# A change to a kernel

A Trainium2 kernel in Tile for eight cores. Each change is traced through the code before it is run; then its result is given, and at the end why.

## The inputs

From the reference program:

~~~python
D_MODEL = 1024
BATCH = 1
SEQ = 1024
DEPTH = 2
N_A_LAYERS = DEPTH // 2
N_B_LAYERS = DEPTH - N_A_LAYERS
M_EXPAND = 2
M_D_INNER = M_EXPAND * D_MODEL
M_HEADDIM = 64
M_HEADS = M_D_INNER // M_HEADDIM
M_GROUPS = 4
M_D_STATE = 128
M_D_CONV = 4
M_CHUNK = 128
M_CONV_DIM = M_D_INNER + 2 * M_GROUPS * M_D_STATE
M_IN_DIM = 2 * M_D_INNER + 2 * M_GROUPS * M_D_STATE + M_HEADS
SB_HEAD_DIM = 64
SB_HEADS = D_MODEL // SB_HEAD_DIM
SB_WIDTH = SB_HEADS * SB_HEAD_DIM
SB_BLOCK = 128
EPS = 1e-6
kernel_name = 'yoco_mamba2_stickbreaking_adaln'
_drawn_inputs = setup_float32
def setup_float32(seed: int = 0) -> dict:
    key = jax.random.key(0)
    ks = jax.random.split(key, 24)
    f32 = jnp.float32
    def nrm(k, shape, fan_in, mult=1.0):
        return jax.random.normal(k, shape, f32) * (mult * fan_in ** -0.5)
    def gain(k, shape):
        return 1.0 + 0.05 * jax.random.normal(k, shape, f32)
    def small(k, shape):
        return 0.01 * jax.random.normal(k, shape, f32)
    x = jax.random.normal(ks[0], (BATCH, SEQ, D_MODEL), f32)
    c = jax.random.normal(ks[1], (BATCH, D_MODEL), f32)
    ada_w = nrm(ks[2], (DEPTH, D_MODEL, 3 * D_MODEL), D_MODEL, 0.5)
    ada_b = small(ks[3], (DEPTH, 3 * D_MODEL))
    norm_g = gain(ks[4], (DEPTH, D_MODEL))
    m_in_w = nrm(ks[5], (N_A_LAYERS, D_MODEL, M_IN_DIM), D_MODEL)
    m_conv_w = nrm(ks[6], (N_A_LAYERS, M_D_CONV, M_CONV_DIM), M_D_CONV)
    m_conv_b = small(ks[7], (N_A_LAYERS, M_CONV_DIM))
    dt0 = jnp.exp(jax.random.uniform(ks[8], (N_A_LAYERS, M_HEADS), f32,
                                     np.log(1e-3).astype(np.float32), np.log(1e-1).astype(np.float32)))
    m_dt_bias = dt0 + jnp.log(-jnp.expm1(-dt0))
    m_a_log = jnp.log(jax.random.uniform(ks[9], (N_A_LAYERS, M_HEADS), f32, 1.0, 16.0))
    m_d = 1.0 + 0.1 * jax.random.normal(ks[10], (N_A_LAYERS, M_HEADS), f32)
    m_norm_g = gain(ks[11], (N_A_LAYERS, M_D_INNER))
    m_out_w = nrm(ks[12], (N_A_LAYERS, M_D_INNER, D_MODEL), M_D_INNER)
    kv_ada_w = nrm(ks[13], (D_MODEL, 2 * D_MODEL), D_MODEL, 0.5)
    kv_ada_b = small(ks[14], (2 * D_MODEL,))
    kv_norm_g = gain(ks[15], (D_MODEL,))
    kv_w = nrm(ks[16], (D_MODEL, 2 * SB_WIDTH), D_MODEL)
    sb_in_w = nrm(ks[17], (N_B_LAYERS, D_MODEL, 2 * SB_WIDTH), D_MODEL)
    sb_out_w = nrm(ks[18], (N_B_LAYERS, SB_WIDTH, D_MODEL), SB_WIDTH)
    final_g = gain(ks[19], (D_MODEL,))
    return {'x': x, 'c': c, 'ada_w': ada_w, 'ada_b': ada_b, 'norm_g': norm_g,
            'm_in_w': m_in_w, 'm_conv_w': m_conv_w, 'm_conv_b': m_conv_b,
            'm_dt_bias': m_dt_bias, 'm_a_log': m_a_log, 'm_d': m_d,
            'm_norm_g': m_norm_g, 'm_out_w': m_out_w,
            'kv_ada_w': kv_ada_w, 'kv_ada_b': kv_ada_b, 'kv_norm_g': kv_norm_g, 'kv_w': kv_w,
            'sb_in_w': sb_in_w, 'sb_out_w': sb_out_w, 'final_g': final_g}
def setup_float32(seed=0):
    import zlib
    import numpy as np
    out = dict(_drawn_inputs(seed))
    spreads = {}
    factors = {'ada_b': 4.536,
     'm_conv_b': 8.0,
     'm_d': 2.99,
     'm_norm_g': 3.998,
     'kv_ada_b': 8.0,
     'kv_norm_g': 7.829}
    for name, (base, spread) in spreads.items():
        noise = np.random.default_rng([zlib.crc32(name.encode()), seed]).standard_normal(out[name].shape)
        drawn = base * np.exp(spread * noise) if base else spread * noise
        out[name] = __import__('jax').numpy.asarray(drawn.astype(out[name].dtype))
    for name, factor in factors.items():
        out[name] = (out[name] * factor).astype(out[name].dtype)
    return out
def setup_inputs():
    return {k: jnp.asarray(v).astype(jnp.bfloat16) for k, v in setup_float32(0).items()}
~~~

## The kernel

This version passes the check below.

~~~python
import itertools
from contextlib import ExitStack
import concourse.bass as bass
from concourse import mybir
from concourse.libnrt import PhysicalAddress
from concourse.replica_groups import get_dma_mask_from_physical, logical_to_physical_core_id
BF = mybir.dt.bfloat16
F32 = mybir.dt.float32
F16 = mybir.dt.float16
ACT = mybir.ActivationFunctionType
ALU = mybir.AluOpType
GROUPS = [list(range(8))]
EPS = 1e-6
NLE = "natural_log_exp_and_others"
SILU = "silu_and_others"
SPLUS = "softplus"
def input_shard_spec():
    eight = ("core_a", "core_b", "hbm")
    return {
        "c": (None, eight),
        "ada_w": (None, eight, None),
        "kv_ada_w": (eight, None),
    }
def kernel(tc, ins, outs):
    with tc.manual_schedule(engines={mybir.EngineType.Activation}):
        body(tc, ins, outs)
def interleave(*gens):
    live = [[g, n] for g, n in gens]
    while live:
        for item in list(live):
            for _ in range(item[1]):
                try:
                    next(item[0])
                except StopIteration:
                    live.remove(item)
                    break
def run(g):
    for _ in g:
        pass
def body(tc, ins, outs):
    nc = tc.nc
    out = outs[0]
    pid = nc.partition_id()
    grp = pid // 2
    V, S, P, T = nc.vector, nc.scalar, nc.gpsimd, nc.tensor
    es = ExitStack()
    with es:
        cst = es.enter_context(tc.sbuf_pool(name="cst", bufs=1))
        ps = es.enter_context(tc.psum_pool(name="ps", bufs=1))
        esa = ExitStack()
        pa = esa.enter_context(tc.sbuf_pool(name="pa", bufs=1))
        def psum(shape, dt=F32, tag="mm"):
            return ps.tile(shape, dt, tag=tag, bufs={"mm": 3, "pac": 2, "aux": 1, "tr": 2}[tag], name=tag)
        def sb(shape, dt=BF, name=None, pool=None):
            return (pool or cst).tile(shape, dt, name=name)
        def tt(o, a, b, op, eng=None):
            return (eng or V).tensor_tensor(out=o, in0=a, in1=b, op=op)
        def act(o, i, f, **kw):
            return S.activation(out=o, in_=i, func=f, **kw)
        def mm(o, l, r, st, sp, **kw):
            return T.matmul(o, l, r, start=st, stop=sp, **kw)
        def exchange(dst, src, nm, repeat=None, rearrange=None):
            with tc.collective(replica_groups=GROUPS, shared_outs=[dst], sems=1, stream=nm) as cc:
                (s,) = cc.sems
                inc = cc.remote_dma_broadcast_einops(dst, src, remote_sem=s, repeat=repeat, rearrange=rearrange)
                cc.wait_inc(s, inc, acquire=[dst])
        def gather_on_rank0(dst, src, nm):
            with tc.collective(replica_groups=GROUPS, shared_outs=[dst], sems=1, stream=nm) as cc:
                (sem,) = cc.sems
                for arm in tc.SwitchCoreId([mybir.EngineType.Pool]):
                    rank = arm.logical % 8
                    phys = [logical_to_physical_core_id(arm.logical - rank + r, arm.node_id_4) for r in range(8)]
                    to = PhysicalAddress.from_phys(phys[0], node_id=arm.node_id_4)
                    masks = [get_dma_mask_from_physical(p, phys[0]) for p in phys]
                    cc.remote_dma(dst[:, rank, :], src, remote_sem=sem, pid=to.pnc, routing_id=to.rid, dma_engine_mask=masks[rank])
                    if rank == 0:
                        cc.wait_inc(sem, sum(bin(m).count("1") for m in masks), acquire=[dst])
        pe = esa.enter_context(tc.sbuf_pool(name="pe", bufs=1))
        ccol = sb([128, 1], BF, "ccol")
        xnat = sb([128, 1024], BF, "xnat", pe)
        adaA = sb([128, 2048], BF, "adaA", pe)
        adaB = sb([128, 6144], BF, "adaB", pa)
        prm = [sb([64, 128], BF, f"prm{i}", pe) for i in range(2)]
        S.dma_start(out=ccol[:], in_=ins["c"].rearrange("a p -> p a"))
        nc.sync.dma_start(out=adaA[:], in_=ins["ada_w"][0, :, 0:2048])
        for q in range(2):
            nc.sync.dma_start(out=xnat[64 * q:64 * q + 64, :], in_=ins["x"][0][bass.ds(pid * 64 + 512 * q, 64), :])
        nc.sync.dma_start(out=prm[0][0:48, :], in_=ins["ada_b"].rearrange("l (a p) -> (l a) p", p=128))
        nc.sync.dma_start(out=prm[0][48:64, :], in_=ins["norm_g"].rearrange("l (a p) -> (l a) p", p=128))
        cwr = ins["m_conv_w"][0]
        conv_cols = [pid * 256, pid * 256 + 128, grp * 128 + 2048, grp * 128 + 2560]
        rows = [
            (0, ins["kv_ada_b"].rearrange("(a p) -> a p", p=128), 16),
            (16, ins["kv_norm_g"].rearrange("(a p) -> a p", p=128), 8),
            (24, ins["m_norm_g"].rearrange("l (a p) -> (l a) p", p=128), 16),
            (40, ins["final_g"].rearrange("(a p) -> a p", p=128), 8),
        ] + [(48 + 4 * i, cwr[:, bass.ds(c0, 128)], 4) for i, c0 in enumerate(conv_cols)]
        mw = ins["m_in_w"][0].rearrange("(k p) n -> p k n", p=128)
        wBCD = pa.tile([128, 8, 260], BF, name="wBCD")
        wX = pa.tile([128, 8, 256], BF, name="wX")
        wZ = pa.tile([128, 8, 256], BF, name="wZ")
        nc.sync.dma_start(out=wBCD[:, :, 0:128], in_=mw[:, :, bass.ds(grp * 128 + 4096, 128)])
        for r0, src, n in rows:
            nc.sync.dma_start(out=prm[1][r0:r0 + n, :], in_=src)
        nc.sync.dma_start(out=wBCD[:, :, 256:260], in_=mw[:, :, bass.ds(pid * 4 + 5120, 4)])
        cb = sb([128, 4], BF, "cb")
        nc.sync.dma_start(out=cb[:, 0:2], in_=ins["m_conv_b"][0][bass.ds(pid * 256, 256)].rearrange("(c p) -> p c", p=128))
        for c in range(2):
            nc.sync.dma_start(out=cb[:, 2 + c:3 + c], in_=ins["m_conv_b"][:, bass.ds(grp * 128 + 2048 + 512 * c, 128)].rearrange("a p -> p a"))
        hp3 = sb([128, 3, 4], BF, "hp3")
        for i, n in enumerate(["m_dt_bias", "m_a_log", "m_d"]):
            nc.sync.dma_start(out=hp3[:, i, :], in_=ins[n][0:1, bass.ds(pid * 4, 4)].broadcast_to([128, 4]))
        load_late = lambda: (
            nc.sync.dma_start(out=wBCD[:, :, 128:256], in_=mw[:, :, bass.ds(grp * 128 + 4608, 128)]),
            nc.sync.dma_start(out=wX[:], in_=mw[:, :, bass.ds(pid * 256 + 2048, 256)]),
        )
        dtb, alog, dsk = hp3[:, 0, :], hp3[:, 1, :], hp3[:, 2, :]
        ident = sb([128, 128], BF, "ident")
        ones = sb([128, 128], BF, "ones")
        nones = sb([128, 128], F16, "nones")
        smask = sb([128, 128], BF, "smask")
        o1024 = sb([128, 128], BF, "o1024")
        o512 = sb([128, 128], BF, "o512")
        triU = sb([128, 128], BF, "triU")
        ntriI = sb([128, 128], F16, "ntriI")
        epsc = sb([128, 1], F32, "epsc")
        V.memset(ones[:], 1.0)
        V.memset(nones[:], -1.0)
        V.memset(o1024[:], 1.0 / 1024)
        V.memset(o512[:], 1.0 / 512)
        V.memset(epsc[:], EPS)
        P.affine_select(out=ident[:], in_=ones[:], pattern=[[1, 128]], compare_op=ALU.is_equal, fill=0.0, base=0, channel_multiplier=-1)
        P.affine_select(out=triU[:], in_=ones[:], pattern=[[1, 128]], compare_op=ALU.is_ge, fill=0.0, base=0, channel_multiplier=-1)
        ntriU = sb([128, 128], BF, "ntriU")
        P.affine_select(out=ntriU[:], in_=nones[:], pattern=[[1, 128]], compare_op=ALU.is_ge, fill=0.0, base=0, channel_multiplier=-1)
        P.affine_select(out=ntriI[:], in_=nones[:], pattern=[[-1, 128]], compare_op=ALU.is_ge, fill=0.0, base=0, channel_multiplier=1)
        P.memset(smask[:], 0.0)
        P.affine_select(out=smask[:], in_=smask[:], pattern=[[1, 128]], compare_op=ALU.is_gt, fill=-1e30, base=0, channel_multiplier=-1)
        nmask = sb([128, 4, 128], BF, "nmask")
        P.memset(nmask[:], 0.0)
        P.affine_select(out=nmask[:], in_=nmask[:], pattern=[[0, 4], [1, 128]], compare_op=ALU.is_ge, fill=-1e30, base=0, channel_multiplier=-1)
        S.preload_act_table_set(SILU)
        cact = sb([128, 1], BF, "cact")
        act(cact[:], ccol[:], ACT.Silu)
        S.preload_act_table_set(NLE)
        vec = sb([128, 64], F32, "vec")
        pcol = sb([128, 128], F32, "pcol")
        recs = {}
        def ada_part(src, lo, n, nm):
            pt = psum([128, n], F32, "pac")
            for i in range(n):
                mm(pt[:, i:i + 1], src[:, i * 128:(i + 1) * 128], cact[:], True, True)
            part = sb([128, n], F32, "part" + nm)
            V.tensor_copy(out=part[:], in_=pt[:])
            rec = recs[nm] = sb([128, 8, n], F32, "rec" + nm)
            exchange(rec[:], part[:], "ada" + nm, repeat="R p f -> S p R f")
            if nm == "a":
                V.tensor_copy(out=wBCD[0:1, 0, 128:129], in_=part[0:1, 0:1])
                V.tensor_copy(out=wX[0:1, 0, 0:1], in_=part[0:1, 0:1])
                load_late()
            V.tensor_reduce(out=vec[:, lo:lo + n], in_=rec[:].rearrange("p r f -> p f r"), axis=mybir.AxisListType.X, op=ALU.add)
            tt(vec[:, lo:lo + n], vec[:, lo:lo + n], pcol[:, lo:lo + n], ALU.add)
        def warm(n, src):
            pw = psum([128, 512], tag="pac")
            for _ in range(n):
                mm(pw[:], ident[:], src, True, True)
        def mk_gs(scale_lo, g_lo, nm):
            t = sb([128, 8], F32, "gs" + nm)
            V.scalar_tensor_tensor(out=t[:], in0=vec[:, scale_lo:scale_lo + 8], scalar=1.0, in1=pcol[:, g_lo:g_lo + 8], op0=ALU.add, op1=ALU.mult)
            return t
        xT = sb([128, 2, 8, 64], BF, "xT")
        px = psum([128, 8, 128], BF, "aux")
        for j in range(8):
            T.transpose(px[:, j, :], xnat[:, j * 128:(j + 1) * 128], ident[:])
        for q in range(2):
            V.tensor_copy(out=xT[:, q], in_=px[:, :, 64 * q:64 * q + 64])
        def norm_T(src, pool, nm):
            sq = pool.tile([128, 8, 64], BF, name="sq" + nm)
            tt(sq[:], src, src, ALU.mult)
            pm = psum([128, 64], F32, "aux")
            for j in range(8):
                mm(pm[:], o1024[:], sq[:, j, :], j == 0, j == 7)
            r = pool.tile([128, 64], F32, name="r" + nm)
            act(r[:], pm[:], ACT.Ln, bias=epsc[:])
            act(r[:], r[:], ACT.Exp, scale=-0.5)
            return r
        def bc8(r):
            return r[:].unsqueeze(1).broadcast_to([128, 8, 64])
        def gather_T(src, dst, nm):
            for j in range(0, 8, 4):
                exchange(dst[j // 4][:], src[:, j:j + 4, :], f"g{nm}{j}", repeat="R p j t -> S p j R t")
        hA = [[cst.tile([128, 4, 8, 64], BF, name=f"hA{q}{i}") for i in range(2)] for q in range(2)]
        xn = [sb([128, 8, 64], BF, f"xn{q}") for q in range(2)]
        pp = psum([128, 2, 64], BF, "tr")
        T.transpose(pp[:, 0, :], prm[0][:], ident[0:64, 0:64])
        V.tensor_copy(out=pcol[:, 0:48], in_=pp[:, 0, 0:48])
        V.tensor_copy(out=pcol[:, 64:80], in_=pp[:, 0, 48:64])
        for q in range(2):
            r = norm_T(xT[:, q], cst, f"x{q}")
            tt(xn[q][:], xT[:, q], bc8(r), ALU.mult)
        with tc.high_priority():
            ada_part(adaA, 0, 16, "a")
            gsA = mk_gs(8, 64, "A")
            for q in range(2):
                for j in range(8):
                    if j % 2:
                        act(xn[q][:, j, :], xn[q][:, j, :], ACT.Identity, scale=gsA[:, j:j + 1], bias=vec[:, j:j + 1])
                    else:
                        V.tensor_scalar(out=xn[q][:, j, :], in0=xn[q][:, j, :], scalar1=gsA[:, j:j + 1], scalar2=vec[:, j:j + 1], op0=ALU.mult, op1=ALU.add)
                gather_T(xn[q], hA[q], f"x{q}")
        warm(5, xn[0][:].rearrange("p j t -> p (j t)"))
        V.tensor_copy(out=wZ[0:1, 0, 0:1], in_=xn[1][0:1, 7, 0:1])
        nc.sync.dma_start(out=wZ[:], in_=mw[:, :, bass.ds(pid * 256, 256)])
        pp2 = psum([128, 64], BF, "tr")
        T.transpose(pp2[:], prm[1][:], ident[0:64, 0:64])
        V.tensor_copy(out=pcol[:, 48:64], in_=pp2[:, 0:16])
        V.tensor_copy(out=pcol[:, 80:128], in_=pp2[:, 16:64])
        cwf = pcol[:, 112:128].rearrange("p (i j) -> p i j", i=4)
        def cols(h, k, t0, n):
            return h[k // 4][:, k % 4, t0 // 64:(t0 + n) // 64, :].rearrange("p a t -> p (a t)")
        def gated(t, ap):
            P.tensor_copy(out=t[0:1, 0, 0:1], in_=ap)
        wO = pa.tile([128, 16, 1024], BF, name="wO")
        wK = sb([128, 8, 128], BF, "wK")
        wV = sb([128, 8, 128], BF, "wV")
        wQ = sb([128, 8, 128], BF, "wQ")
        wG = sb([128, 8, 128], BF, "wG")
        wF = sb([128, 8, 1024], BF, "wF")
        kvw = ins["kv_w"].rearrange("(k p) n -> p k n", p=128)
        sbw = ins["sb_in_w"][0].rearrange("(k p) n -> p k n", p=128)
        adaB6 = adaB[:].rearrange("p (a b) -> p a b", a=6)
        def mk_shift(lo, nm):
            t = sb([128, 8], BF, "sh" + nm)
            V.tensor_copy(out=t[:], in_=vec[:, lo:lo + 8])
            return t
        def scaled(w, gs):
            for k in range(8):
                V.tensor_scalar(out=w[:, k, :], in0=w[:, k, :], scalar1=gs[:, k:k + 1], scalar2=None, op0=ALU.mult)
        def col_bias(pt, w, c0, sh):
            for k in range(8):
                mm(pt, w[:, k, c0:c0 + 128], sh[:, k:k + 1], k == 0, k == 7)
        def row_bias(pt, w, c0, n, sh):
            for k in range(8):
                mm(pt, sh[:, k:k + 1].broadcast_to([128, 128]), w[:, k, c0:c0 + n], k == 0, k == 7)
        dbias = sb([128, 4], F32, "dbias")
        V.tensor_copy(out=dbias[:], in_=dtb)
        aneg = sb([128, 4], F32, "aneg")
        act(aneg[:], alog, ACT.Exp)
        V.tensor_scalar(out=aneg[:], in0=aneg[:], scalar1=-1.0, scalar2=None, op0=ALU.mult)
        diagD = sb([128, 2, 128], BF, "diagD")
        for ct in range(2):
            tt(diagD[:, ct, :].rearrange("p (e f) -> p e f", e=2), ident[:].rearrange("p (e f) -> p e f", e=2),
               dsk[:, 2 * ct:2 * ct + 2].unsqueeze(2).broadcast_to([128, 2, 64]), ALU.mult, eng=P)
        cdiag = sb([128, 2, 4, 128], BF, "cdiag")
        for c in (0, 1):
            tt(cdiag[:, c], ident[:].unsqueeze(1).broadcast_to([128, 4, 128]),
               cwf[:, c, :].unsqueeze(2).broadcast_to([128, 4, 128]), ALU.mult, eng=P)
        mng = sb([128, 16], BF, "mng")
        V.tensor_copy(out=mng[:], in_=pcol[:, 88:104])
        cbf = sb([128, 4], F32, "cbf")
        V.tensor_copy(out=cbf[:], in_=cb[:])
        tmp = esa.enter_context(tc.sbuf_pool(name="tmp", bufs=2, reuse_waits="tile"))
        dt = sb([128, 8, 4], F32, "dt")
        am = sb([128, 8, 4], BF, "am")
        acn = sb([128, 8, 4], F32, "acn")
        wend = sb([128, 8, 4], F32, "wend")
        dec = sb([128, 8, 4], F32, "dec")
        eac = sb([128, 8, 4], F32, "eac")
        def dt_stage(q):
            b = [128, 4, 4]
            cs = slice(4 * q, 4 * q + 4)
            pdt = psum(b, F32, "aux")
            for c in range(4):
                for k in range(8):
                    mm(pdt[:, c, :], cols(hA[q], k, c * 128, 128), wBCD[:, k, 256:260], k == 0, k == 7)
            raw = tmp.tile(b, F32, name="raw")
            tt(raw[:], pdt[:], dbias[:].unsqueeze(1).broadcast_to(b), ALU.add)
            yield
            ax = tmp.tile(b, F32, name="ax")
            act(ax[:], raw[:], ACT.Abs)
            act(ax[:], ax[:], ACT.Exp, scale=-1.0)
            act(ax[:], ax[:], ACT.Ln, bias=1.0)
            yield
            V.scalar_tensor_tensor(out=dt[:, cs], in0=raw[:], scalar=0.0, in1=ax[:], op0=ALU.max, op1=ALU.add)
            tt(am[:, cs], dt[:, cs], aneg[:].unsqueeze(1).broadcast_to(b), ALU.mult)
            pac = psum([128, 2, 4, 4], F32, "aux")
            mm(pac[:, 0], triU[:], am[:, cs], True, True)
            mm(pac[:, 1], ones[:], am[:, cs], True, True)
            V.tensor_scalar(out=acn[:, cs], in0=pac[:, 0], scalar1=-1.0, scalar2=None, op0=ALU.mult)
            tt(wend[:, cs], pac[:, 1], acn[:, cs], ALU.add)
            yield
            act(wend[:, cs], wend[:, cs], ACT.Exp)
            act(dec[:, cs], pac[:, 1], ACT.Exp)
            act(eac[:, cs], acn[:, cs], ACT.Exp, scale=-1.0)
        u = [pa.tile([128, 1028], BF, name=f"u{i}") for i in range(4)]
        for i in range(4):
            V.memset(u[i][:, 0:3], 0.0)
        xbc = [pa.tile([128, 1024], BF, name=f"xbc{i}") for i in range(4)]
        sz = pa.tile([128, 8, 256], BF, name="sz")
        wsel = {0: (wX, 0), 1: (wX, 128), 2: (wBCD, 0), 3: (wBCD, 128)}
        conv_pe = {(1, 0), (1, 1)}
        accs = {}
        def inproj_xbc(q, order=(2, 3, 0, 1)):
            for i in order:
                w, c0 = wsel[i]
                pt = psum([128, 512])
                for k in range(8):
                    mm(pt[:], w[:, k, c0:c0 + 128], cols(hA[q], k, 0, 512), k == 0, k == 7)
                o = 3 + 512 * q
                S.copy(u[i][:, o:o + 512], pt[:])
                if (q, i) not in conv_pe:
                    if q:
                        acc = adaB[:, 1024 * (i - 2):1024 * (i - 1)].bitcast(F32)
                    else:
                        acc = tmp.tile([128, 512], F32, name=f"acc{i}", bufs=1)[:]
                    b = 512 * q
                    V.tensor_scalar(out=acc, in0=u[i][:, b:b + 512], scalar1=cwf[:, i, 0:1], scalar2=cbf[:, i:i + 1], op0=ALU.mult, op1=ALU.add)
                    for j in range(1, 4):
                        V.scalar_tensor_tensor(out=acc, in0=u[i][:, b + j:b + j + 512], scalar=cwf[:, i, j:j + 1], in1=acc, op0=ALU.mult, op1=ALU.add)
                    accs[q, i] = acc
                yield
        def silu_xbc(q):
            hs = slice(512 * q, 512 * q + 512)
            for i in (2, 3, 0, 1):
                if (q, i) in conv_pe:
                    pt = psum([128, 512], tag="pac")
                    for j in range(4):
                        mm(pt[:], cdiag[:, i, j, :], u[i][:, 512 * q + j:512 * q + j + 512], j == 0, j == 3)
                    act(xbc[i][:, hs], pt[:], ACT.Silu, bias=cbf[:, i:i + 1])
                else:
                    act(xbc[i][:, hs], accs[q, i], ACT.Silu)
        def z_stage(q):
            for c in range(4):
                pt = psum([128, 256])
                for k in range(8):
                    mm(pt[:], cols(hA[q], k, c * 128, 128), wZ[:, k, :], k == 0, k == 7)
                act(sz[:, 4 * q + c, :], pt[:], ACT.Silu)
        b4 = [128, 4, 128]
        yT = [pa.tile([128, 8, 2, 64], BF, name=f"yT{q}") for q in range(2)]
        state = [None, None]
        sd = {}
        def ssd_a(c):
            ts = slice(c * 128, c * 128 + 128)
            BT, CT = xbc[2][:, ts], xbc[3][:, ts]
            pac2 = psum(b4, tag="pac")
            for h in range(4):
                mm(pac2[:, h, :], am[:, c, h:h + 1].broadcast_to([128, 128]), triU[:], h == 0, False, skip_group_check=True)
            mm(pac2[:], ntriU[:], am[:, c, :].unsqueeze(2).broadcast_to(b4), False, False, skip_group_check=True)
            mm(pac2[:], ident[:], nmask[:], False, True, skip_group_check=True)
            psc = psum([128, 128], F32, "aux")
            mm(psc[:], BT, CT, True, True)
            ptr = psum([128, 3, 128], BF, "tr")
            T.transpose(ptr[:, 0, :], xbc[0][:, ts], ident[:])
            T.transpose(ptr[:, 1, :], xbc[1][:, ts], ident[:])
            T.transpose(ptr[:, 2, :], BT, ident[:])
            L = tmp.tile(b4, BF, name="L", bufs=3)
            act(L[:], pac2[:], ACT.Exp)
            sc = tmp.tile([128, 128], BF, name="sc", bufs=3)
            S.copy(sc[:], psc[:])
            xdt = tmp.tile([128, 4, 64], BF, name="xdt", bufs=4)
            tt(xdt[:], ptr[:, 0:2, :].rearrange("p a (b c) -> p (a b) c", b=2), dt[:, c, :].unsqueeze(2).broadcast_to([128, 4, 64]), ALU.mult)
            Bn = xw = None
            if c < 7:
                Bn = tmp.tile([128, 128], BF, name="Bn", bufs=3)
                S.copy(Bn[:], ptr[:, 2, :])
                xw = tmp.tile([128, 4, 64], BF, name="xw", bufs=3)
                tt(xw[:], xdt[:], wend[:, c, :].unsqueeze(2).broadcast_to([128, 4, 64]), ALU.mult, eng=P)
            sd[c] = [L, sc, xdt, Bn, xw]
        def ssd_b(c):
            L, sc, xdt, Bn, xw = sd[c]
            ts = slice(c * 128, c * 128 + 128)
            st = state[0]
            pso = psum([128, 2, 4, 64])
            if c < 7:
                mm(pso[:, 0], Bn[:], xw[:], True, c == 0, skip_group_check=True)
                if c > 0:
                    mm(pso[:, 0], ident[:], state[1][:], False, True, skip_group_check=True)
            if c > 0:
                mm(pso[:, 1], xbc[3][:, ts], st[:], True, True, skip_group_check=True)
            if c < 7:
                st2 = tmp.tile([128, 4, 64], BF, name="st", bufs=2)
                S.copy(st2[:], pso[:, 0])
                if c < 6:
                    sdc = tmp.tile([128, 4, 64], BF, name="sdc")
                    tt(sdc[:], st2[:], dec[:, c + 1, :].unsqueeze(2).broadcast_to([128, 4, 64]), ALU.mult)
                    state[1] = sdc
                state[0] = st2
            yo = None
            if c > 0:
                yo = tmp.tile([128, 4, 64], BF, name="yo")
                tt(yo[:], pso[:, 1], eac[:, c, :].unsqueeze(2).broadcast_to([128, 4, 64]), ALU.mult)
            M = tmp.tile(b4, BF, name="M")
            tt(M[:], L[:], sc[:].unsqueeze(1).broadcast_to(b4), ALU.mult)
            sd[c] = [M, xdt, yo]
        def ssd_c(c):
            M, xdt, yo = sd[c]
            ts = slice(c * 128, c * 128 + 128)
            py = psum([128, 4, 64])
            if c > 0:
                mm(py[:], ident[:], yo[:], True, False, skip_group_check=True)
            for ct in range(2):
                mm(py[:, 2 * ct:2 * ct + 2, :], xbc[ct][:, ts], diagD[:, ct, :], c == 0 and ct == 0, False, skip_group_check=True)
            for h in range(4):
                mm(py[:, h, :], M[:, h, :], xdt[:, h, :], False, h == 3, skip_group_check=True)
            yn = tmp.tile([128, 256], BF, name="yn")
            tt(yn[:], py[:].rearrange("p a b -> p (a b)"), sz[:, c, :], ALU.mult)
            sd[c] = yn
        def ssd_d(c):
            yn = sd.pop(c)
            q, cc = c // 4, c % 4
            pty = psum([128, 2, 128], BF, "tr")
            for ct in range(2):
                T.transpose(pty[:, ct, :], yn[:, ct * 128:(ct + 1) * 128], ident[:])
            S.copy(yT[q][:, 2 * cc:2 * cc + 2].rearrange("p s a t -> p a s t"), pty[:].rearrange("p a (s t) -> p a s t", s=2))
        def ssd():
            ssd_a(0)
            ssd_a(1)
            ssd_b(0)
            for c in range(8):
                if c < 7:
                    ssd_b(c + 1)
                yield
                if c < 6:
                    ssd_a(c + 2)
                yield
                ssd_c(c)
                if c > 0:
                    ssd_d(c - 1)
                yield
            ssd_d(7)
        yall = [sb([128, 8, 2, 64], BF, f"yall{q}") for q in range(2)]
        x1T = [sb([128, 8, 64], F32, f"x1T{q}") for q in range(2)]
        hB = hA
        rowx = []
        def row_stage(q):
            exchange(yall[q][:], yT[q][:], f"y{q}", rearrange="R p S a t -> S p R a t")
            yield
            ya = yall[q][:].rearrange("p (g e) a t -> p g (e a) t", g=4)
            sq = tmp.tile([128, 4, 4, 64], BF, name="ysq")
            tt(sq[:], ya, ya, ALU.mult)
            yb = tmp.tile([128, 4, 4, 64], BF, name="yb")
            tt(yb[:], ya, mng[:].rearrange("p (g e) -> p g e", g=4).unsqueeze(3).broadcast_to([128, 4, 4, 64]), ALU.mult)
            pm = psum([128, 4, 64], F32, "aux")
            for a in range(4):
                mm(pm[:], o512[:], sq[:, :, a, :], a == 0, a == 3)
            if q == 0:
                warm(5, sq[:, 0:2].rearrange("p g e t -> p (g e t)"))
            r = tmp.tile([128, 4, 64], F32, name="yr")
            act(r[:], pm[:], ACT.Ln, bias=epsc[:])
            rb = tmp.tile([128, 4, 64], BF, name="yrb")
            act(rb[:], r[:], ACT.Exp, scale=-0.5)
            tt(yb[:], yb[:], rb[:].unsqueeze(2).broadcast_to([128, 4, 4, 64]), ALU.mult)
            yield
            pos = [psum([128, 4, 64], tag="tr" if q else "mm") for _ in range(2)]
            for d in range(8):
                po = pos[d // 4][:, d % 4, :]
                for k in range(16):
                    mm(po, wO[:, k, d * 128:(d + 1) * 128], yb[:, k // 4, k % 4, :], k == 0, k == 15)
                if d % 2:
                    yield
            if q == 1:
                warm(6, rowx[0])
            for i, po in enumerate(pos):
                n = 4
                ds = slice(n * i, n * i + n)
                t = tmp.tile([128, n, 64], F32, name="x1m")
                tt(t[:], po[:], vec[:, 16 + n * i:16 + n * i + n].unsqueeze(2).broadcast_to([128, n, 64]), ALU.mult)
                tt(x1T[q][:, ds, :], t[:], xT[:, q, ds, :], ALU.add)
            yield
            r = norm_T(x1T[q][:], tmp, "y")
            xn = tmp.tile([128, 8, 64], BF, name="xn1")
            tt(xn[:], x1T[q][:], bc8(r), ALU.mult)
            rowx.append(xn[:].rearrange("p j t -> p (j t)"))
            gather_T(xn, hB[q], f"y{q}")
            yield
        def layer2_weights():
            gsK = mk_gs(56, 80, "K")
            shK = mk_shift(48, "K")
            gsQ = mk_gs(32, 72, "Q")
            shQ = mk_shift(24, "Q")
            pb2 = psum([128, 3], F32, "tr")
            for i, (w, sh) in enumerate([(wK, shK), (wQ, shQ), (wG, shQ)]):
                col_bias(pb2[:, i:i + 1], w, 0, sh)
            V.tensor_copy(out=kqb[:], in_=pb2[:])
            pvb = psum([128, 128], F32, "tr")
            row_bias(pvb[:], wV, 0, 128, shK)
            V.tensor_copy(out=vbias[:], in_=pvb[:])
            for w, gs in ((wK, gsK), (wQ, gsQ), (wV, gsK), (wG, gsQ)):
                scaled(w, gs)
            yield
        L2 = {"K": wK, "Q": wQ, "V": wV, "G": wG}
        kqb = sb([128, 3], F32, "kqb")
        vbias = sb([128, 128], F32, "vbias")
        kT = sb([128, 2, 1024], BF, "kT")
        for h in range(2):
            P.memset(kT[64 - 64 * h:128 - 64 * h, h, :], 0.0)
        qT = sb([128, 1024], BF, "qT")
        sg = sb([128, 1024], BF, "sg")
        vn = sb([128, 8, 128], BF, "vn")
        def kq_stage(q):
            for nm in "KQ":
                pt = psum([128, 512], tag="pac")
                for k in range(8):
                    mm(pt[:], L2[nm][:, k, :], cols(hB[q], k, 0, 512), k == 0, k == 7)
                hs = slice(q * 512, q * 512 + 512)
                if nm == "K":
                    for h in range(2):
                        hp = slice(64 * h, 64 * h + 64)
                        V.tensor_scalar(out=kT[hp, h, hs], in0=pt[hp], scalar1=kqb[hp, 0:1], scalar2=None, op0=ALU.add)
                else:
                    V.tensor_scalar(out=qT[:, hs], in0=pt[:], scalar1=kqb[:, 1:2], scalar2=0.125, op0=ALU.add, op1=ALU.mult)
                yield
        def g_stage(q):
            pt = psum([128, 512], tag="pac")
            for k in range(8):
                mm(pt[:], L2["G"][:, k, :], cols(hB[q], k, 0, 512), k == 0, k == 7)
            V.tensor_scalar(out=graw[:, q * 512:q * 512 + 512], in0=pt[:], scalar1=kqb[:, 2:3], scalar2=None, op0=ALU.add)
        def g_silu(q):
            hs = slice(q * 512, q * 512 + 512)
            e = at.tile([128, 512], F32, name="ge", bufs=2)
            V.tensor_scalar(out=e[:], in0=graw[:, hs], scalar1=-1.0, scalar2=80.0, op0=ALU.mult, op1=ALU.min)
            act(e[:], e[:], ACT.Exp)
            act(e[:], e[:], ACT.Ln, bias=1.0)
            act(e[:], e[:], ACT.Exp, scale=-1.0)
            tt(sg[:, hs], e[:], graw[:, hs], ALU.mult)
        def v_stage(q):
            for c in range(4):
                pt = psum([128, 128], tag="tr")
                for k in range(8):
                    mm(pt[:], cols(hB[q], k, c * 128, 128), L2["V"][:, k, :], k == 0, k == 7)
                tt(vn[:, 4 * q + c, :], pt[:], vbias[:], ALU.add)
                yield
        sp, SS = {}, {}
        def rng(q, i):
            return max(0, i * 128 - 512 * q)
        def logits(q, i, st_only):
            c0 = rng(q, i)
            pts = []
            for h in range(2):
                pt = psum([128, 512], tag="mm" if st_only else next(banks))
                mm(pt[:, 0:512 - c0], kT[:, h, i * 128:i * 128 + 128], qT[:, 512 * q + c0:512 * q + 512], True, st_only, skip_group_check=True)
                pts.append(pt)
            return pts
        def sp_stage(q, at):
            for i in range(4 * q + 3, -1, -1):
                n = 512 - rng(q, i)
                for h, pt in enumerate(logits(q, i, True)):
                    key = (q, h, i)
                    sp[key] = at.tile([128, n], F16, name=f"sp{q}{h}{i}")
                    act(sp[key][:], pt[:, 0:n], ACT.Softplus)
                    if i >= 4 * q:
                        P.affine_select(out=sp[key][:, 0:128], in_=sp[key][:, 0:128], pattern=[[1, 128]], compare_op=ALU.is_gt, fill=0.0, base=0, channel_multiplier=-1)
                    if i == 4 * q + 3:
                        continue
                    up = (q, h, i + 1)
                    if i == 4 * q + 2:
                        SS[key] = sp[up]
                        continue
                    w1 = 512 - rng(q, i + 1)
                    w2 = SS[up].shape[1]
                    t = at.tile([128, w1], F16, name=f"ss{q}{h}{i}")
                    if w1 > w2:
                        V.tensor_copy(out=t[:, 0:w1 - w2], in_=sp[up][:, 0:w1 - w2])
                    tt(t[:, w1 - w2:], sp[up][:, w1 - w2:], SS[up][:], ALU.add)
                    SS[key] = t
                yield
        og = [sb([128, 8, 64], BF, f"og{q}") for q in range(2)]
        banks = itertools.cycle(["mm", "tr", "mm", "tr", "mm", "aux"])
        def exp_stage(q, at):
            po = [psum([128, 512], F32, "pac"), psum([128, 512], F32, "pac")]
            last = 4 * q + 3
            aa = {}
            def pv(lo, hi):
                for i in range(lo, hi):
                    c0 = rng(q, i)
                    for h in range(2):
                        hp = slice(64 * h, 64 * h + 64)
                        mm(po[h][hp, c0:512], vn[:, i, hp], aa[i, h][:, 0:512 - c0], i == 0, i == last, skip_group_check=True)
            for i in range(last + 1):
                c0 = rng(q, i)
                n = 512 - c0
                for h, pt in enumerate(logits(q, i, False)):
                    key = (q, h, i)
                    a = aa[i, h] = at.tile([128, n], BF, name=f"a{q}{h}{i}")
                    w = SS[key].shape[1] if i < last else 0
                    if i >= 4 * q:
                        mm(pt[:, 0:128], ident[:], smask[:], False, False, skip_group_check=True)
                    mm(pt[:, 0:n], ntriI[:], sp[key][:], False, not w, skip_group_check=True)
                    if w:
                        mm(pt[:, n - w:n], nones[:], SS[key][:], False, True, skip_group_check=True)
                    act(a[:, 0:n], pt[:, 0:n], ACT.Exp)
                if i == 6:
                    pv(0, 4)
                yield
            pv(4 * q, last + 1)
            for h in range(2):
                hp = slice(64 * h, 64 * h + 64)
                tt(og[q][hp].rearrange("p s t -> p (s t)"), po[h][hp, :], sg[hp, q * 512:q * 512 + 512], ALU.mult)
        outr = out[0].rearrange("(q r t) f -> q t r f", q=2, r=8)
        def final_stage(q, at):
            oall = at.tile([128, 8, 64], BF, name=f"oall{q}")
            exchange(oall[:], og[q][:], f"o{q}", rearrange="R p S t -> S p R t")
            yield
            x2 = at.tile([128, 8, 64], BF, name=f"x2{q}")
            pos = [psum([128, 8 // (q + 1), 64]) for _ in range(q + 1)]
            for d in range(8):
                po = pos[d * (q + 1) // 8][:, d % (8 // (q + 1)), :]
                for k in range(8):
                    mm(po, wF[:, k, d * 128:(d + 1) * 128], oall[:, k, :], k == 0, k == 7)
            yield
            ptf = psum([64, 8, 128], BF, "tr")
            for i, po in enumerate(pos):
                n = 8 // (q + 1)
                ds = slice(n * i, n * i + n)
                t = at.tile([128, n, 64], F32, name=f"x2m{q}{i}")
                tt(t[:], po[:], vec[:, 40 + n * i:40 + n * i + n].unsqueeze(2).broadcast_to([128, n, 64]), ALU.mult)
                tt(x2[:, ds, :], t[:], x1T[q][:, ds, :], ALU.add)
                for d in range(n * i, n * i + n):
                    T.transpose(ptf[:, d, :], x2[:, d, :], ident[:])
            yield
            sq = at.tile([64, 1024], BF, name=f"sq{q}")
            ss = at.tile([64, 1], F32, name=f"ssq{q}")
            flat = ptf[:].rearrange("p a b -> p (a b)")
            act(sq[:], flat, ACT.Square, accum_out=ss[:])
            act(ss[:], ss[:], ACT.Ln, scale=1.0 / 1024, bias=epsc[0:64])
            act(ss[:], ss[:], ACT.Exp, scale=-0.5)
            ob = at.tile([64, 1024], BF, name=f"ob{q}")
            for e in range(2):
                hs = slice(512 * e, 512 * e + 512)
                V.scalar_tensor_tensor(out=ob[:, hs], in0=flat[:, hs], scalar=ss[:], in1=fgB[:, hs], op0=ALU.mult, op1=ALU.mult)
            for e in range(2):
                hs = slice(512 * e, 512 * e + 512)
                gather_on_rank0(fin[q][:, e], ob[:, hs], f"f{q}{e}")
                nc.sync.dma_start(out=outr[q][:, :, hs], in_=fin[q][:, e])
            yield
        def later_loads():
            ready = hA[1][1][0:1, 0, 0, 0:1]
            for i in (0, 1, 4):
                gated(adaB6[:, i:i + 1, :], ready)
            nc.sync.dma_start(out=adaB[:, 0:1024], in_=ins["ada_w"][0, :, 2048:3072])
            nc.sync.dma_start(out=adaB[:, 1024:4096], in_=ins["ada_w"][1])
            nc.sync.dma_start(out=adaB[:, 4096:6144], in_=ins["kv_ada_w"][:])
            for t, src in [
                (wK, kvw[:, :, bass.ds(pid * 128, 128)]),
                (wV, kvw[:, :, bass.ds(pid * 128 + 1024, 128)]),
                (wQ, sbw[:, :, bass.ds(pid * 128, 128)]),
                (wG, sbw[:, :, bass.ds(pid * 128 + 1024, 128)]),
                (wO, ins["m_out_w"][0].rearrange("(k p) n -> p k n", p=128)),
                (wF, ins["sb_out_w"][0].rearrange("(k p) n -> p k n", p=128)),
            ]:
                if t is wO:
                    ada_part(adaB, 16, 48, "b")
                if t is wK:
                    gated(t, adaB[0:1, 4096:4097])
                elif t is wO:
                    gated(t, recs["b"][0:1, 0, 0:1])
                elif t is wF:
                    gated(t, recs["b"][0:1, 0, 0:1])
                else:
                    gated(t, adaB[0:1, 4096:4097])
                nc.sync.dma_start(out=t[:], in_=src)
        def steps(g, n):
            for _ in range(n):
                next(g, None)
        in0 = inproj_xbc(0)
        steps(in0, 2)
        run(dt_stage(0))
        run(in0)
        later_loads()
        in1 = inproj_xbc(1)
        d1 = dt_stage(1)
        steps(in1, 1)
        with tc.high_priority():
            steps(d1, 1)
        steps(in1, 2)
        with tc.high_priority():
            steps(d1, 2)
        run(in1)
        run(d1)
        S.preload_act_table_set(SILU)
        for q in range(2):
            silu_xbc(q)
            z_stage(q)
            if q == 0:
                run(layer2_weights())
        S.preload_act_table_set(NLE)
        g, r0, r1 = ssd(), row_stage(0), row_stage(1)
        steps(g, 15)
        steps(r0, 1)
        run(g)
        steps(r1, 1)
        steps(r0, 1)
        steps(r0, 1)
        steps(r1, 1)
        run(r0)
        run(r1)
        run(kq_stage(0))
        esa.close()
        at = es.enter_context(tc.sbuf_pool(name="at", bufs=1, reuse_waits="tile"))
        fin = [at.tile([64, 2, 8, 512], BF, name=f"fin{q}") for q in range(2)]
        graw = at.tile([128, 1024], F32, name="graw")
        fgB = at.tile([64, 1024], BF, name="fgB")
        nc.sync.dma_start(out=fgB[:], in_=ins["final_g"][:].unsqueeze(0).broadcast_to([64, 1024]))
        for q in range(2):
            P.tensor_copy(out=fin[q][0:1, 0, 0, 0:1], in_=hA[1][1][0:1, 0, 0, 0:1])
            nc.sync.dma_start(out=fin[q][:].rearrange("t e r f -> t e (r f)").rearrange("t e (r f) -> t e r f", f=1024), in_=ins["sb_out_w"][0][512 * q:512 * q + 512, :].rearrange("(t e r) f -> t e r f", e=2, r=4))
        S.preload_act_table_set(SPLUS)
        run(sp_stage(0, at))
        run(kq_stage(1))
        run(sp_stage(1, at))
        for q in range(2):
            run(v_stage(q))
            g_stage(q)
        S.preload_act_table_set(NLE)
        x0, x1, f0, f1 = exp_stage(0, at), exp_stage(1, at), final_stage(0, at), final_stage(1, at)
        steps(x0, 2)
        g_silu(0)
        run(x0)
        steps(f0, 1)
        steps(x1, 2)
        g_silu(1)
        run(x1)
        steps(f1, 1)
        steps(f0, 2)
        steps(f1, 1)
        run(f0)
        run(f1)
~~~

## The check

Each version is built for the chip and then run in the instruction-level simulator with its race detector on. The run must end, and the outputs must be finite and agree with the reference within bounds. A version can fail by a data race, a semaphore race, a deadlock, NaN or inf, wrong values, a read of memory that it has not written, or a refusal by the build. The simulator fills memory that was never written with NaN and refuses most reads of bytes that still belong to an earlier tile. Tile gives a tile its slot at its first write; tiles of one tag take their slots in the order in which the code first writes them, while other ready work may be reordered; a deadlock over slots is found when the kernel is built.

## Change 1, to the kernel above

~~~diff
--- before.py
+++ after.py
@@ -75,6 +75,19 @@
                     cc.remote_dma(dst[:, rank, :], src, remote_sem=sem, pid=to.pnc, routing_id=to.rid, dma_engine_mask=masks[rank])
                     if rank == 0:
                         cc.wait_inc(sem, sum(bin(m).count("1") for m in masks), acquire=[dst])
+        def pair_share(dst, src, nm):
+            with tc.collective(replica_groups=GROUPS, shared_outs=[dst], sems=1, stream=nm) as cc:
+                (sem,) = cc.sems
+                for arm in tc.SwitchCoreId([mybir.EngineType.Pool]):
+                    rank = arm.logical % 8
+                    phys = [logical_to_physical_core_id(arm.logical - rank + r, arm.node_id_4) for r in range(8)]
+                    inc = 0
+                    for r in (rank, rank ^ 1):
+                        to = PhysicalAddress.from_phys(phys[r], node_id=arm.node_id_4)
+                        cc.remote_dma(dst[:, rank % 2, :], src, remote_sem=sem, pid=to.pnc, routing_id=to.rid,
+                                      dma_engine_mask=get_dma_mask_from_physical(phys[rank], phys[r]))
+                        inc += bin(get_dma_mask_from_physical(phys[r], phys[rank])).count("1")
+                    cc.wait_inc(sem, inc, acquire=[dst])
         pe = esa.enter_context(tc.sbuf_pool(name="pe", bufs=1))
         ccol = sb([128, 1], BF, "ccol")
         xnat = sb([128, 1024], BF, "xnat", pe)
@@ -88,7 +101,8 @@
         nc.sync.dma_start(out=prm[0][0:48, :], in_=ins["ada_b"].rearrange("l (a p) -> (l a) p", p=128))
         nc.sync.dma_start(out=prm[0][48:64, :], in_=ins["norm_g"].rearrange("l (a p) -> (l a) p", p=128))
         cwr = ins["m_conv_w"][0]
-        conv_cols = [pid * 256, pid * 256 + 128, grp * 128 + 2048, grp * 128 + 2560]
+        bc0 = grp * 128 + (pid % 2) * 512
+        conv_cols = [pid * 256, pid * 256 + 128, bc0 + 2048]
         rows = [
             (0, ins["kv_ada_b"].rearrange("(a p) -> a p", p=128), 16),
             (16, ins["kv_norm_g"].rearrange("(a p) -> a p", p=128), 8),
@@ -96,22 +110,20 @@
             (40, ins["final_g"].rearrange("(a p) -> a p", p=128), 8),
         ] + [(48 + 4 * i, cwr[:, bass.ds(c0, 128)], 4) for i, c0 in enumerate(conv_cols)]
         mw = ins["m_in_w"][0].rearrange("(k p) n -> p k n", p=128)
-        wBCD = pa.tile([128, 8, 260], BF, name="wBCD")
+        wBCD = pa.tile([128, 8, 132], BF, name="wBCD")
         wX = pa.tile([128, 8, 256], BF, name="wX")
         wZ = pa.tile([128, 8, 256], BF, name="wZ")
-        nc.sync.dma_start(out=wBCD[:, :, 0:128], in_=mw[:, :, bass.ds(grp * 128 + 4096, 128)])
+        nc.sync.dma_start(out=wBCD[:, :, 0:128], in_=mw[:, :, bass.ds(bc0 + 4096, 128)])
         for r0, src, n in rows:
             nc.sync.dma_start(out=prm[1][r0:r0 + n, :], in_=src)
-        nc.sync.dma_start(out=wBCD[:, :, 256:260], in_=mw[:, :, bass.ds(pid * 4 + 5120, 4)])
-        cb = sb([128, 4], BF, "cb")
+        nc.sync.dma_start(out=wBCD[:, :, 128:132], in_=mw[:, :, bass.ds(pid * 4 + 5120, 4)])
+        cb = sb([128, 3], BF, "cb")
         nc.sync.dma_start(out=cb[:, 0:2], in_=ins["m_conv_b"][0][bass.ds(pid * 256, 256)].rearrange("(c p) -> p c", p=128))
-        for c in range(2):
-            nc.sync.dma_start(out=cb[:, 2 + c:3 + c], in_=ins["m_conv_b"][:, bass.ds(grp * 128 + 2048 + 512 * c, 128)].rearrange("a p -> p a"))
+        nc.sync.dma_start(out=cb[:, 2:3], in_=ins["m_conv_b"][:, bass.ds(bc0 + 2048, 128)].rearrange("a p -> p a"))
         hp3 = sb([128, 3, 4], BF, "hp3")
         for i, n in enumerate(["m_dt_bias", "m_a_log", "m_d"]):
             nc.sync.dma_start(out=hp3[:, i, :], in_=ins[n][0:1, bass.ds(pid * 4, 4)].broadcast_to([128, 4]))
         load_late = lambda: (
-            nc.sync.dma_start(out=wBCD[:, :, 128:256], in_=mw[:, :, bass.ds(grp * 128 + 4608, 128)]),
             nc.sync.dma_start(out=wX[:], in_=mw[:, :, bass.ds(pid * 256 + 2048, 256)]),
         )
         dtb, alog, dsk = hp3[:, 0, :], hp3[:, 1, :], hp3[:, 2, :]
@@ -155,7 +167,6 @@
             rec = recs[nm] = sb([128, 8, n], F32, "rec" + nm)
             exchange(rec[:], part[:], "ada" + nm, repeat="R p f -> S p R f")
             if nm == "a":
-                V.tensor_copy(out=wBCD[0:1, 0, 128:129], in_=part[0:1, 0:1])
                 V.tensor_copy(out=wX[0:1, 0, 0:1], in_=part[0:1, 0:1])
                 load_late()
             V.tensor_reduce(out=vec[:, lo:lo + n], in_=rec[:].rearrange("p r f -> p f r"), axis=mybir.AxisListType.X, op=ALU.add)
@@ -215,7 +226,7 @@
         T.transpose(pp2[:], prm[1][:], ident[0:64, 0:64])
         V.tensor_copy(out=pcol[:, 48:64], in_=pp2[:, 0:16])
         V.tensor_copy(out=pcol[:, 80:128], in_=pp2[:, 16:64])
-        cwf = pcol[:, 112:128].rearrange("p (i j) -> p i j", i=4)
+        cwf = pcol[:, 112:124].rearrange("p (i j) -> p i j", i=3)
         def cols(h, k, t0, n):
             return h[k // 4][:, k % 4, t0 // 64:(t0 + n) // 64, :].rearrange("p a t -> p (a t)")
         def gated(t, ap):
@@ -257,7 +268,7 @@
                cwf[:, c, :].unsqueeze(2).broadcast_to([128, 4, 128]), ALU.mult, eng=P)
         mng = sb([128, 16], BF, "mng")
         V.tensor_copy(out=mng[:], in_=pcol[:, 88:104])
-        cbf = sb([128, 4], F32, "cbf")
+        cbf = sb([128, 3], F32, "cbf")
         V.tensor_copy(out=cbf[:], in_=cb[:])
         tmp = esa.enter_context(tc.sbuf_pool(name="tmp", bufs=2, reuse_waits="tile"))
         dt = sb([128, 8, 4], F32, "dt")
@@ -272,7 +283,7 @@
             pdt = psum(b, F32, "aux")
             for c in range(4):
                 for k in range(8):
-                    mm(pdt[:, c, :], cols(hA[q], k, c * 128, 128), wBCD[:, k, 256:260], k == 0, k == 7)
+                    mm(pdt[:, c, :], cols(hA[q], k, c * 128, 128), wBCD[:, k, 128:132], k == 0, k == 7)
             raw = tmp.tile(b, F32, name="raw")
             tt(raw[:], pdt[:], dbias[:].unsqueeze(1).broadcast_to(b), ALU.add)
             yield
@@ -292,15 +303,16 @@
             act(wend[:, cs], wend[:, cs], ACT.Exp)
             act(dec[:, cs], pac[:, 1], ACT.Exp)
             act(eac[:, cs], acn[:, cs], ACT.Exp, scale=-1.0)
-        u = [pa.tile([128, 1028], BF, name=f"u{i}") for i in range(4)]
-        for i in range(4):
+        u = [pa.tile([128, 1028], BF, name=f"u{i}") for i in range(3)]
+        for i in range(3):
             V.memset(u[i][:, 0:3], 0.0)
-        xbc = [pa.tile([128, 1024], BF, name=f"xbc{i}") for i in range(4)]
+        xbc = [pa.tile([128, 1024], BF, name=f"xbc{i}") for i in range(3)]
+        bc = [pa.tile([128, 2, 512], BF, name=f"bc{q}") for q in range(2)]
         sz = pa.tile([128, 8, 256], BF, name="sz")
-        wsel = {0: (wX, 0), 1: (wX, 128), 2: (wBCD, 0), 3: (wBCD, 128)}
+        wsel = {0: (wX, 0), 1: (wX, 128), 2: (wBCD, 0)}
         conv_pe = {(1, 0), (1, 1)}
         accs = {}
-        def inproj_xbc(q, order=(2, 3, 0, 1)):
+        def inproj_xbc(q, order=(2, 0, 1)):
             for i in order:
                 w, c0 = wsel[i]
                 pt = psum([128, 512])
@@ -321,7 +333,7 @@
                 yield
         def silu_xbc(q):
             hs = slice(512 * q, 512 * q + 512)
-            for i in (2, 3, 0, 1):
+            for i in (2, 0, 1):
                 if (q, i) in conv_pe:
                     pt = psum([128, 512], tag="pac")
                     for j in range(4):
@@ -329,6 +341,8 @@
                     act(xbc[i][:, hs], pt[:], ACT.Silu, bias=cbf[:, i:i + 1])
                 else:
                     act(xbc[i][:, hs], accs[q, i], ACT.Silu)
+                if i == 2:
+                    pair_share(bc[q][:], xbc[i][:, hs], f"bc{q}")
         def z_stage(q):
             for c in range(4):
                 pt = psum([128, 256])
@@ -341,7 +355,7 @@
         sd = {}
         def ssd_a(c):
             ts = slice(c * 128, c * 128 + 128)
-            BT, CT = xbc[2][:, ts], xbc[3][:, ts]
+            BT, CT = (bc[c // 4][:, i, c % 4 * 128:c % 4 * 128 + 128] for i in range(2))
             pac2 = psum(b4, tag="pac")
             for h in range(4):
                 mm(pac2[:, h, :], am[:, c, h:h + 1].broadcast_to([128, 128]), triU[:], h == 0, False, skip_group_check=True)
@@ -376,7 +390,7 @@
                 if c > 0:
                     mm(pso[:, 0], ident[:], state[1][:], False, True, skip_group_check=True)
             if c > 0:
-                mm(pso[:, 1], xbc[3][:, ts], st[:], True, True, skip_group_check=True)
+                mm(pso[:, 1], bc[c // 4][:, 1, c % 4 * 128:c % 4 * 128 + 128], st[:], True, True, skip_group_check=True)
             if c < 7:
                 st2 = tmp.tile([128, 4, 64], BF, name="st", bufs=2)
                 S.copy(st2[:], pso[:, 0])
@@ -672,7 +686,7 @@
         steps(in1, 1)
         with tc.high_priority():
             steps(d1, 1)
-        steps(in1, 2)
+        steps(in1, 1)
         with tc.high_priority():
             steps(d1, 2)
         run(in1)
~~~

### Trace

1. The hunks, in the diff's order.
 - `pair_share` is new: one collective, one semaphore, a Pool `SwitchCoreId`, two `remote_dma` calls and a `wait_inc` per arm.
 - `conv_cols` goes from four entries to three, through `bc0`; `rows` (which fill `prm[1]`) follow from it.
 - `wBCD` goes from 260 to 132 columns, with the dt weights at 128:132; `cb` goes from 4 to 3 columns.
 - `load_late` and its gating copy lose the C part.
 - `cwf` becomes `pcol[:, 112:124]`; `cbf` becomes 3 wide.
 - `dt_stage` reads `wBCD[:, k, 128:132]`.
 - `u`, `xbc` and `wsel` go to three; `bc[q]`, [128, 2, 512] BF, is new.
 - The orders become (2, 0, 1); `silu_xbc` calls `pair_share`.
 - `ssd_a` and `ssd_b` read `bc`; the driver takes one step of `in1` fewer.

2. `pair_share`, destinations. For rank 0 the loop takes r = 0 and 1, writing `dst[:, 0, :]` on itself and on core 1. Rank 1 takes r = 1 and 0 and writes `dst[:, 1, :]` on both. Rank 6 pairs with 7, rank 7 with 6. Each `bc[q]` half gets one writer, and both halves are covered on every core. The source is `xbc[2][:, hs]`, [128, 512], equal in shape to the slice.

3. `pair_share`, count. The wait adds the set bits of `get_dma_mask_from_physical(phys[r], phys[rank])` for r = itself and its peer: sender first, receiver second. The send uses `(phys[rank], phys[r])`, again sender first. The wait on core 1 therefore equals the increments core 0 and core 1 send to core 1. Only the full sum meets it, and `bcq` names a separate stream per q. `wait_inc` stands in every arm with `acquire=[dst]`, so the reads of `bc` come after the landing. How the builder treats a wait in every arm is not printed; nothing printed contradicts it.

4. B against C. `bc0 = grp * 128 + (pid % 2) * 512`. For pid 0, column 4096 is group 0 of B. For pid 1, 4608 is group 0 of C. For pid 7, grp 3, 384 + 512 + 4096 = 4992, the last C group. Even ranks thus supply B in slot 0, odd ranks C in slot 1. In `ssd_a`, `BT` takes i = 0 and `CT` i = 1. Conv channels follow: `bc0 + 2048` is 2048 for B and 2560 for C, matching the removed columns. Sound.

5. Weights of the narrow tile. The first DMA writes `wBCD[:, :, 0:128]`, the second 128:132. `wsel[2]` reads 0:128 and `dt_stage` reads 128:132. The removed load filled only columns that are gone, and its gate goes with it. Every read column has a writer.

6. `cb` has columns 0:2 and 2:3 written, and `cbf` copies all three. `u[0..2]` have 0:3 zeroed and 3:1027 copied for q = 0 and 1. For q = 1, i = 2, `acc` is `adaB[:, 0:1024]`, 512 F32. `conv_pe` covers (1, 0) and (1, 1), so no other slice arises. All written before use.

7. `prm[1]`. Are all of its 64 rows still written? The fixed rows cover 0:16, 16:24, 24:40 and 40:48. The list `[(48 + 4 * i, cwr[:, bass.ds(c0, 128)], 4) for i, c0 in enumerate(conv_cols)]` now has i = 0, 1, 2: rows 48:52, 52:56, 56:60. Before, i = 3 wrote 60:64. The tile is still `sb([64, 128], BF, f"prm{i}", pe)`, and no memset touches it.

8. The reader of `prm[1]`. `T.transpose(pp2[:], prm[1][:], ident[0:64, 0:64])` was not changed and takes all 64 partitions. Rows 60 to 63, 256 bytes in each of four partitions, have no writer under this name. `prm` is made at the kernel's start in a pool with bufs=1, so no earlier use of the tile fills them; the bytes are the simulator's NaN fill.

9. Does the narrower `cwf` close this? It only spares the later use of `pcol[:, 124:128]`. The transpose still reads rows 60:64, and `V.tensor_copy(out=pcol[:, 80:128], in_=pp2[:, 16:64])` still moves the resulting columns 60:64 into `pcol[:, 124:128]`. The Trainium skill's TensorE page defines the PE transpose as a matmul of the data with the identity, `in.T @ identity`. If the four rows enter as products, NaN times 0 is NaN in every column of `pp2`, which would spoil the kv biases, gains and conv taps. If the values merely pass through, NaN is limited to four columns. In either case an unwritten operand is read on every core and every schedule.

10. Remaining places. `in1` yields three times: one step, one step, then `run`. `in0` takes two and then one. `ssd_b` indexes `bc[c // 4][:, 1, ...]`, for c = 7 columns 384:512 of `bc[1]`, in range. `diagD` and `cdiag` use `cwf[:, 0]` and `cwf[:, 1]`, present. `bc[q]` has its own name, so no slot is shared. SBUF: `u` and `xbc` each lose one tile of about 2 KiB and `bc` adds 4 KiB, while `wBCD` shrinks by 2 KiB; growth is none.

11. Weighing. The pair exchange, the largest addition, is consistent in slots, counts and order as far as printed. The fault sits in a side effect of shortening `conv_cols`: four rows of `prm[1]` are never loaded, yet the 64-row transpose reads them early, before any conv output. It depends on no timing. The first failure expected is that read of never-written memory at the transpose; the alternative label is the NaN it carries into `pcol`.

Verdict before the run: it reads memory that it has not written, or goes out of bounds (chance of passing: 4 in 100).

### Result

The version produced NaN or inf.

~~~text
concourse.bass_interp.WorkerFailure: Worker process crashed during simulation: 1 (exit code 1), 2 (exit code 1), 3 (exit code 1), 4 (exit code 1), 5 (exit code 1), 6 (exit code 1), 7 (exit code 1), 8 (exit code 1)
Worker 1 raised bass_rust.NonfiniteError: tr_307 has 512 nan elements, 8.333333333333332%
(The other workers' errors are in this exception's `raised`, and on stderr.)
~~~

## Trying a fix

Steps 7 to 9 found it. `tr_307` fits `pp2` as read by the copy into `pcol[:, 80:128]`: 128 × 48 is 6144 elements, and the four columns from unloaded rows 60:64 of `prm[1]` are 512, or 8.33 per cent. The NaN passed through.

~~~diff
--- before.py
+++ after.py
@@ -224,7 +224,7 @@
         nc.sync.dma_start(out=wZ[:], in_=mw[:, :, bass.ds(pid * 256, 256)])
         pp2 = psum([128, 64], BF, "tr")
-        T.transpose(pp2[:], prm[1][:], ident[0:64, 0:64])
+        T.transpose(pp2[:, 0:60], prm[1][0:60, :], ident[0:60, 0:60])
         V.tensor_copy(out=pcol[:, 48:64], in_=pp2[:, 0:16])
-        V.tensor_copy(out=pcol[:, 80:128], in_=pp2[:, 16:64])
+        V.tensor_copy(out=pcol[:, 80:124], in_=pp2[:, 16:60])
         cwf = pcol[:, 112:124].rearrange("p (i j) -> p i j", i=3)
         def cols(h, k, t0, n):
~~~

The transpose now takes the 60 loaded rows and the copy moves 44 written columns; `cwf` ends at 124, so nothing reads `pcol[:, 124:128]`. Sixty is even, so the bf16 transpose pairs stay whole, and no space is added. The remaining risk is `pair_share`, which the first fault may have hidden: its sends and counts match in the printed code, but no run has confirmed them yet. Chance of passing: 84 in 100.

The patched version passed the check.

The run confirms that with the four rows out of the transpose and the four columns out of the copy, nothing non-finite is left, and that `pair_share` passes the check; the patched version was not run on a chip. The patch cures the fault for the check and gives up nothing: columns 124 to 127 of `pcol` had no reader. Neither of its two lines was tested alone.

## Why change 1 failed

The rule comes from the check: memory that was never written holds NaN. Here the transpose carried that NaN into `pp2`, and the report fits the copy that reads it there; that no later line reads the four columns did not save the version. Before the change, the fourth entry of `conv_cols` filled rows 60 to 63 of `prm[1]`, so the 64-row transpose found every row loaded.

On a chip, if the transpose passes values through as the simulator's did, which nothing printed shows, stale values there would end in four columns of `pcol` that no printed line reads.

On a chip. Only the checker objects to this; by the code and the pages no harm to the result on a chip follows (not run).

The trace in hindsight. The forecast before the first run was right on the cause: steps 7 and 8 decided it by counting rows 48:60 and finding the reader that still takes 64.

Step 11 is false in "The first failure expected is that read of never-written memory at the transpose": the report is a `NonfiniteError`, whose element count fits the later copy out of `pp2`. The verdict's label, a read of memory not written, was therefore wrong as well. That count also settles step 9's open choice, since the other columns stayed finite.

Step 3 left the arms' waits open; settled facts close it: `wait_inc` only declares a count, and reads of `bc` after the join wait for the largest over the arms. The patched version keeps that exchange and passes.

The sums in steps 4, 6, 8 and 10 hold on recount. Step 10 is wrong that `diagD` uses `cwf`: it is built from `ident` and `dsk`, and of the two only `cdiag` reads `cwf[:, 0]` and `cwf[:, 1]`; the slip does not touch the cause.

To carry over. When a change shortens a list of loads that fills rows of a shared staging tile, check that every whole-tile reader, such as a transpose and the copy out of it, shrinks to the rows still written, or that the rows left out are written some other way.
